# Vector-engine ordering edges between the last PLE gate column block and the following row norm

A Trainium2 kernel in Tile, reviewed for correctness before it was run.

## The reference

~~~python
import jax, jax.numpy as jnp
from jax import lax
import numpy as np
D_MODEL = 1024
BATCH = 1
SEQ = 512
DEPTH = 2
GRID_W = 64
PLE_DIM = 256
HEAD_DIM = 64
ATTN_HEADS = 8
ATTN_KV_HEADS = 2
GLA_HEADS = 4
MLSTM_HEADS = 4
ATTN_WIDTH = ATTN_HEADS * HEAD_DIM
KV_WIDTH = ATTN_KV_HEADS * HEAD_DIM
GLA_WIDTH = GLA_HEADS * HEAD_DIM
MLSTM_WIDTH = MLSTM_HEADS * HEAD_DIM
MIX_WIDTH = ATTN_WIDTH + GLA_WIDTH + MLSTM_WIDTH
GLA_RANK = 16
GLA_TAU = 16.0
CHUNK = 64
Q_BLOCK = 128
ROPE_THETA = 10000.0
ROPE_AXIS_DIM = HEAD_DIM // 2
CONV_W = 3
N_GROUPS = 4
EXPERTS_PER_GROUP = 4
N_EXPERTS = N_GROUPS * EXPERTS_PER_GROUP
TOP_K = 2
D_EXPERT = 512
EPS = 1e-6
NEG = -1e30
IN_SIZES = (ATTN_WIDTH, KV_WIDTH, KV_WIDTH,
            GLA_WIDTH, GLA_WIDTH, GLA_WIDTH, GLA_WIDTH, 2 * GLA_RANK,
            MLSTM_WIDTH, MLSTM_WIDTH, MLSTM_WIDTH, MLSTM_WIDTH, 4 * MLSTM_HEADS)
IN_WIDTH = sum(IN_SIZES)
kernel_name = "hybrid_gqa_gla_mlstm_hiermoe_encoder"
F32 = jnp.float32
def rms_norm(x, g):
    xf = x.astype(F32)
    y = xf * lax.rsqrt(jnp.mean(xf * xf, axis=-1, keepdims=True) + EPS)
    return (y * g.astype(F32)).astype(x.dtype)
def split_cols(z, sizes):
    out, off = [], 0
    for s in sizes:
        out.append(z[..., off:off + s])
        off += s
    return out
def axial_rope_tables(T):
    rows = T // GRID_W
    row = jnp.repeat(jnp.arange(rows, dtype=F32), GRID_W)
    col = jnp.tile(jnp.arange(GRID_W, dtype=F32), rows)
    inv = ROPE_THETA ** (-jnp.arange(0, ROPE_AXIS_DIM, 2, dtype=F32) / ROPE_AXIS_DIM)
    ang_r = row[:, None] * inv[None, :]
    ang_c = col[:, None] * inv[None, :]
    return (jnp.cos(ang_r), jnp.sin(ang_r), jnp.cos(ang_c), jnp.sin(ang_c))
def rotate(xa, cos, sin):
    half = ROPE_AXIS_DIM // 2
    x1, x2 = xa[..., :half], xa[..., half:]
    c = cos[:, None, :]
    s = sin[:, None, :]
    return jnp.concatenate([x1 * c - x2 * s, x2 * c + x1 * s], axis=-1)
def apply_axial_rope(x, tables):
    cr, sr, cc, sc = tables
    xf = x.astype(F32)
    out = jnp.concatenate([rotate(xf[..., :ROPE_AXIS_DIM], cr, sr),
                           rotate(xf[..., ROPE_AXIS_DIM:], cc, sc)], axis=-1)
    return out.astype(x.dtype)
def grouped_query_attention(q, k, v):
    B, T = q.shape[0], q.shape[1]
    nb = T // Q_BLOCK
    G = ATTN_HEADS // ATTN_KV_HEADS
    qb = q.reshape(B, nb, Q_BLOCK, ATTN_KV_HEADS, G, HEAD_DIM).transpose(1, 0, 3, 4, 2, 5)
    kt = k.transpose(0, 2, 1, 3)
    vt = v.transpose(0, 2, 1, 3)
    scale = HEAD_DIM ** -0.5
    def block(qblk):
        s = jnp.einsum('bkgqd,bksd->bkgqs', qblk, kt, preferred_element_type=F32) * scale
        pr = jax.nn.softmax(s, axis=-1).astype(vt.dtype)
        return jnp.einsum('bkgqs,bksd->bkgqd', pr, vt)
    o = lax.map(block, qb)
    return o.transpose(1, 0, 4, 2, 3, 5).reshape(B, T, ATTN_WIDTH)
def gla_causal(q, k, v, la):
    B, H, T, dk = q.shape
    n = T // CHUNK
    q, k, v, la = [a.reshape(B, H, n, CHUNK, a.shape[-1]) for a in (q, k, v, la)]
    b = jnp.cumsum(la, axis=-2)
    b_mid = b[..., CHUNK // 2 - 1:CHUNK // 2, :]
    b_last = b[..., -1:, :]
    mask = jnp.tril(jnp.ones((CHUNK, CHUNK), dtype=bool))
    a = jnp.einsum('bhncd,bhnsd->bhncs', q * jnp.exp(b - b_mid), k * jnp.exp(b_mid - b))
    a = jnp.where(mask, a, 0.0)
    o_intra = jnp.einsum('bhncs,bhnse->bhnce', a, v)
    kv = jnp.einsum('bhncd,bhnce->bhnde', k * jnp.exp(b_last - b), v)
    decay = jnp.exp(b_last[..., 0, :])
    def step(S, inp):
        dec, kvc = inp
        return dec[..., None] * S + kvc, S
    S0 = jnp.zeros((B, H, dk, v.shape[-1]), F32)
    _, S_prev = lax.scan(step, S0, (jnp.moveaxis(decay, 2, 0), jnp.moveaxis(kv, 2, 0)))
    S_prev = jnp.moveaxis(S_prev, 0, 2)
    o_inter = jnp.einsum('bhncd,bhnde->bhnce', q * jnp.exp(b), S_prev)
    return (o_intra + o_inter).reshape(B, H, T, -1)
def mlstm_causal(q, k, v, logi, logf):
    B, H, T, d = q.shape
    n = T // CHUNK
    q, k, v = [a.reshape(B, H, n, CHUNK, d) for a in (q, k, v)]
    logi = logi.reshape(B, H, n, CHUNK)
    b = jnp.cumsum(logf.reshape(B, H, n, CHUNK), axis=-1)
    b_last = b[..., -1]
    g = b_last[..., None] - b + logi
    def step(carry, inp):
        C_s, n_s, m_s = carry
        a_c, g_c, k_c, v_c = inp
        m_new = jnp.maximum(a_c + m_s, jnp.max(g_c, axis=-1))
        w_prev = jnp.exp(a_c + m_s - m_new)
        w_k = jnp.exp(g_c - m_new[..., None])
        C_new = w_prev[..., None, None] * C_s + jnp.einsum('bhc,bhcd,bhce->bhde', w_k, k_c, v_c)
        n_new = w_prev[..., None] * n_s + jnp.einsum('bhc,bhcd->bhd', w_k, k_c)
        return (C_new, n_new, m_new), (C_s, n_s, m_s)
    init = (jnp.zeros((B, H, d, d), F32), jnp.zeros((B, H, d), F32), jnp.full((B, H), NEG, F32))
    xs = (jnp.moveaxis(b_last, 2, 0), jnp.moveaxis(g, 2, 0),
          jnp.moveaxis(k, 2, 0), jnp.moveaxis(v, 2, 0))
    _, (Cp, Np, Mp) = lax.scan(step, init, xs)
    Cp = jnp.moveaxis(Cp, 0, 2)
    Np = jnp.moveaxis(Np, 0, 2)
    Mp = jnp.moveaxis(Mp, 0, 2)
    mask = jnp.tril(jnp.ones((CHUNK, CHUNK), dtype=bool))
    inter = b + Mp[..., None]
    logD = b[..., :, None] - b[..., None, :] + logi[..., None, :]
    logD = jnp.where(mask, logD, NEG)
    m = jnp.maximum(inter, jnp.max(logD, axis=-1))
    w_inter = jnp.exp(inter - m)
    s = jnp.einsum('bhncd,bhnsd->bhncs', q, k) * jnp.exp(logD - m[..., None])
    num = w_inter[..., None] * jnp.einsum('bhncd,bhnde->bhnce', q, Cp) \
        + jnp.einsum('bhncs,bhnse->bhnce', s, v)
    den = w_inter * jnp.einsum('bhncd,bhnd->bhnc', q, Np) + jnp.sum(s, axis=-1)
    h = num / jnp.maximum(jnp.abs(den), jnp.exp(-m))[..., None]
    return h.reshape(B, H, T, d)
def to_heads(a, n_heads):
    B, T = a.shape[0], a.shape[1]
    return a.astype(F32).reshape(B, T, n_heads, HEAD_DIM).transpose(0, 2, 1, 3)
def flip_t(a):
    return jnp.flip(a, axis=2)
def gla_branch(gq, gk, gv, gg, glr, w_dec, b_dec, norm_g):
    B, T = gq.shape[0], gq.shape[1]
    q = to_heads(gq, GLA_HEADS) * HEAD_DIM ** -0.5
    k = to_heads(gk, GLA_HEADS)
    v = to_heads(gv, GLA_HEADS)
    lr = glr.astype(F32)
    wd = w_dec.astype(F32)
    bd = b_dec.astype(F32)
    la_f = to_heads(jax.nn.log_sigmoid(lr[..., :GLA_RANK] @ wd[0] + bd[0]) / GLA_TAU, GLA_HEADS)
    la_b = to_heads(jax.nn.log_sigmoid(lr[..., GLA_RANK:] @ wd[1] + bd[1]) / GLA_TAU, GLA_HEADS)
    o = gla_causal(q, k, v, la_f) \
        + flip_t(gla_causal(flip_t(q), flip_t(k), flip_t(v), flip_t(la_b)))
    o = rms_norm(o.transpose(0, 2, 1, 3), norm_g).reshape(B, T, GLA_WIDTH)
    return (o * jax.nn.silu(gg.astype(F32))).astype(gq.dtype)
def centred_conv(x, w, b):
    T = x.shape[1]
    pad = CONV_W // 2
    xp = jnp.pad(x, ((0, 0), (pad, pad), (0, 0)))
    return sum(xp[:, j:j + T] * w[j] for j in range(CONV_W)) + b
def mlstm_branch(mq, mk, mv, mo, mg, conv_w, conv_b, b_in, b_fg, norm_g):
    B, T = mq.shape[0], mq.shape[1]
    qk = jax.nn.silu(centred_conv(jnp.concatenate([mq, mk], axis=-1), conv_w, conv_b))
    q = to_heads(qk[..., :MLSTM_WIDTH], MLSTM_HEADS)
    k = to_heads(qk[..., MLSTM_WIDTH:], MLSTM_HEADS) * HEAD_DIM ** -0.5
    v = to_heads(mv, MLSTM_HEADS)
    gates = mg.astype(F32).transpose(0, 2, 1)
    Hm = MLSTM_HEADS
    bi = b_in.astype(F32)
    bf = b_fg.astype(F32)
    logi_f = gates[:, 0:Hm] + bi[0][None, :, None]
    logf_f = jax.nn.log_sigmoid(gates[:, Hm:2 * Hm] + bf[0][None, :, None])
    logi_b = gates[:, 2 * Hm:3 * Hm] + bi[1][None, :, None]
    logf_b = jax.nn.log_sigmoid(gates[:, 3 * Hm:4 * Hm] + bf[1][None, :, None])
    h = mlstm_causal(q, k, v, logi_f, logf_f) \
        + flip_t(mlstm_causal(flip_t(q), flip_t(k), flip_t(v), flip_t(logi_b), flip_t(logf_b)))
    h = rms_norm(h.transpose(0, 2, 1, 3), norm_g).reshape(B, T, MLSTM_WIDTH)
    return (h * jax.nn.sigmoid(mo.astype(F32))).astype(mq.dtype)
def hier_moe(h, w_group, b_group, w_router, b_router, w_gate, w_up, w_down):
    B, T, D = h.shape
    t = h.reshape(-1, D)
    gl = (t @ w_group + b_group).astype(F32)
    gi = jnp.argmax(gl, axis=-1)
    g_prob = jnp.take_along_axis(jax.nn.softmax(gl, axis=-1), gi[:, None], axis=-1)
    el = (t @ w_router + b_router).astype(F32).reshape(-1, N_GROUPS, EXPERTS_PER_GROUP)
    el_sel = jnp.take_along_axis(el, gi[:, None, None], axis=1)[:, 0]
    top_v, top_i = lax.top_k(el_sel, TOP_K)
    top_w = jax.nn.softmax(top_v, axis=-1) * g_prob
    eid = gi[:, None] * EXPERTS_PER_GROUP + top_i
    comb = jnp.sum(jax.nn.one_hot(eid, N_EXPERTS, dtype=F32) * top_w[..., None], axis=1)
    y = jnp.zeros((t.shape[0], D), F32)
    for e in range(N_EXPERTS):
        a = jax.nn.silu(t @ w_gate[e]) * (t @ w_up[e])
        y = y + comb[:, e:e + 1] * (a @ w_down[e]).astype(F32)
    return y.astype(h.dtype).reshape(B, T, D)
def setup_inputs(seed: int = 0) -> dict:
    key = jax.random.key(seed)
    ks = jax.random.split(key, 32)
    L = DEPTH
    def nrm(k, shape, scale):
        return jax.random.normal(k, shape, F32) * scale
    def gain(k, shape):
        return 1.0 + 0.02 * jax.random.normal(k, shape, F32)
    return {
        "x": nrm(ks[0], (BATCH, SEQ, D_MODEL), 1.0),
        "p": nrm(ks[1], (DEPTH, BATCH, SEQ, PLE_DIM), 1.0),
        "norm_mix_g": gain(ks[2], (L, D_MODEL)),
        "w_in": nrm(ks[3], (L, D_MODEL, IN_WIDTH), D_MODEL ** -0.5),
        "attn_q_norm_g": gain(ks[4], (L, HEAD_DIM)),
        "attn_k_norm_g": gain(ks[5], (L, HEAD_DIM)),
        "gla_w_decay": nrm(ks[6], (L, 2, GLA_RANK, GLA_WIDTH), GLA_RANK ** -0.5),
        "gla_b_decay": nrm(ks[7], (L, 2, GLA_WIDTH), 0.1),
        "gla_out_norm_g": gain(ks[8], (L, HEAD_DIM)),
        "mlstm_conv_w": nrm(ks[9], (L, CONV_W, 2 * MLSTM_WIDTH), CONV_W ** -0.5),
        "mlstm_conv_b": nrm(ks[10], (L, 2 * MLSTM_WIDTH), 0.02),
        "mlstm_b_input": nrm(ks[11], (L, 2, MLSTM_HEADS), 0.1),
        "mlstm_b_forget": jnp.linspace(3.0, 6.0, MLSTM_HEADS, dtype=F32)
                          + nrm(ks[12], (L, 2, MLSTM_HEADS), 0.1),
        "mlstm_out_norm_g": gain(ks[13], (L, HEAD_DIM)),
        "w_out": nrm(ks[14], (L, MIX_WIDTH, D_MODEL), MIX_WIDTH ** -0.5),
        "norm_ffn_g": gain(ks[15], (L, D_MODEL)),
        "w_group": nrm(ks[16], (L, D_MODEL, N_GROUPS), D_MODEL ** -0.5),
        "b_group": nrm(ks[17], (L, N_GROUPS), 0.01),
        "w_router": nrm(ks[18], (L, D_MODEL, N_EXPERTS), D_MODEL ** -0.5),
        "b_router": nrm(ks[19], (L, N_EXPERTS), 0.01),
        "w_expert_gate": nrm(ks[20], (L, N_EXPERTS, D_MODEL, D_EXPERT), D_MODEL ** -0.5),
        "w_expert_up": nrm(ks[21], (L, N_EXPERTS, D_MODEL, D_EXPERT), D_MODEL ** -0.5),
        "w_expert_down": nrm(ks[22], (L, N_EXPERTS, D_EXPERT, D_MODEL), D_EXPERT ** -0.5),
        "norm_ple_g": gain(ks[23], (L, D_MODEL)),
        "w_ple_gate": nrm(ks[24], (L, D_MODEL, D_MODEL), D_MODEL ** -0.5),
        "w_ple_proj": nrm(ks[25], (L, PLE_DIM, D_MODEL), PLE_DIM ** -0.5),
        "final_norm_g": gain(ks[26], (D_MODEL,)),
    }
def reference(x, p, norm_mix_g, w_in, attn_q_norm_g, attn_k_norm_g, gla_w_decay, gla_b_decay,
              gla_out_norm_g, mlstm_conv_w, mlstm_conv_b, mlstm_b_input, mlstm_b_forget,
              mlstm_out_norm_g, w_out, norm_ffn_g, w_group, b_group, w_router, b_router,
              w_expert_gate, w_expert_up, w_expert_down, norm_ple_g, w_ple_gate, w_ple_proj,
              final_norm_g):
    B, T, _ = x.shape
    rope = axial_rope_tables(T)
    for i in range(DEPTH):
        h = rms_norm(x, norm_mix_g[i])
        z = h @ w_in[i]
        (aq, ak, av, gq, gk, gv, gg, glr, mq, mk, mv, mo, mg) = split_cols(z, IN_SIZES)
        aq = rms_norm(aq.reshape(B, T, ATTN_HEADS, HEAD_DIM), attn_q_norm_g[i])
        ak = rms_norm(ak.reshape(B, T, ATTN_KV_HEADS, HEAD_DIM), attn_k_norm_g[i])
        aq = apply_axial_rope(aq, rope)
        ak = apply_axial_rope(ak, rope)
        av = av.reshape(B, T, ATTN_KV_HEADS, HEAD_DIM)
        attn_out = grouped_query_attention(aq, ak, av)
        gla_out = gla_branch(gq, gk, gv, gg, glr, gla_w_decay[i], gla_b_decay[i],
                             gla_out_norm_g[i])
        ml_out = mlstm_branch(mq, mk, mv, mo, mg, mlstm_conv_w[i], mlstm_conv_b[i],
                              mlstm_b_input[i], mlstm_b_forget[i],
                              mlstm_out_norm_g[i])
        mix = jnp.concatenate([attn_out.astype(x.dtype), gla_out, ml_out], axis=-1)
        x = x + mix @ w_out[i]
        x = x + hier_moe(rms_norm(x, norm_ffn_g[i]), w_group[i], b_group[i], w_router[i],
                         b_router[i], w_expert_gate[i], w_expert_up[i], w_expert_down[i])
        gate = jax.nn.sigmoid(rms_norm(x, norm_ple_g[i]) @ w_ple_gate[i])
        x = x + gate * (p[i] @ w_ple_proj[i])
    return rms_norm(x, final_norm_g)
_drawn_inputs = setup_inputs
def setup_inputs(seed=0):
    import zlib
    import numpy as np
    out = dict(_drawn_inputs(seed))
    spreads = {}
    factors = {'attn_q_norm_g': 8.0,
     'attn_k_norm_g': 6.739,
     'gla_out_norm_g': 3.198,
     'mlstm_conv_b': 2.728,
     'mlstm_b_input': 6.541,
     'mlstm_out_norm_g': 3.214,
     'b_group': 8.0,
     'b_router': 2.736,
     'norm_ple_g': 5.773,
     'final_norm_g': 2.8}
    for name, (base, spread) in spreads.items():
        noise = np.random.default_rng([zlib.crc32(name.encode()), seed]).standard_normal(out[name].shape)
        drawn = base * np.exp(spread * noise) if base else spread * noise
        out[name] = __import__('jax').numpy.asarray(drawn.astype(out[name].dtype))
    for name, factor in factors.items():
        out[name] = (out[name] * factor).astype(out[name].dtype)
    return out
~~~

## The kernel before

This version passed the check below.

Parts that the change does not touch are left out, as marked.

~~~python
import itertools
import numpy as np
import concourse.bass as bass
import concourse.tile as tile
from concourse import mybir
from concourse.ap import dram_disjoint_views
from concourse._compat import with_exitstack
from concourse.masks import make_identity
from contextlib import ExitStack, contextmanager
F32 = mybir.dt.float32
F32R = mybir.dt.float32r
BF16 = mybir.dt.bfloat16
I32 = mybir.dt.int32
AF = mybir.ActivationFunctionType
OP = mybir.AluOpType
AX = mybir.AxisListType
PSUM = bass.MemoryType.PSUM
DRAM = bass.MemoryType.DRAM
T = 512
D = 1024
NT = 4
KD = 8
EPS = 1e-6
BIG = 1e30
CAP, CAPS, NBIG, NFIX = 112, 64, 11, 3
NSLOT = 64
E8O = (15, 12, 11, 10, 5, 6, 7, 8, 9, 13, 14, 1, 4, 3, 0, 2)
QBO = (0, 1, 2, 3, 4, 8, 5, 9, 6, 10, 7, 11, 0, 3, 4, 5, 0, 3, 6, 9, 1, 2, 4, 5, 7, 8, 10, 11)
QAT, QAM = (0, 1, 2, 3, 4, 13, 14, 15), (5, 6, 7, 0, 1, 2, 3, 4)
WOUT = [(0, range(6)), (1, range(6)), (2, range(6)), (3, range(7)), (0, (6,)), (1, (6,)), (2, (6,))]
LTAIL = 1
LTB, LL = 0, 1
GS0 = ()
XA = ()
NM = 10
SQ = ()
W0_, WT, W1, W2 = 24, 3, 0, 22
ND = (0, 1)
TT = (2, 1)
X0, XL = 2, 2
XO = (2, 1)
GT = 2
EU = 1
DA, DB, DC, DD, DE, DF = 14, 2, 2, 3, 1, 1
GZ = "vv"
WW = "ta"
Z2, G2 = 1, 1
NP, NQ, NH, NG, TP = 14, 15, 5, 0, 2
YH = (2, 2, 2, 2)
WG1 = (3, 3, 3)
PREP = 5
LAT = 3
# ... lines 53 to 55 left out
SX, SPR, SY, SW = (0, 1), (2, 3), (4, 5, 6, 8), (13, 14, 15, 9)
NZT, NAT, NPA, NPB, NPC = 5, 6, 16, 12, 4
@with_exitstack
def tile_encoder(ctx: ExitStack, tc: tile.TileContext, A, out):
    nc = tc.nc
    v, s, g, pe = nc.vector, nc.scalar, nc.gpsimd, nc.tensor
    L = A["w_in"].shape[0]
    const = ctx.enter_context(tc.tile_pool(name="const", bufs=1))
    sm = ctx.enter_context(tc.tile_pool(name="sm", bufs=4))
    p8 = [ctx.enter_context(tc.tile_pool(name=f"p8_{i}", bufs=1)) for i in range(4)]
    pg = ctx.enter_context(tc.tile_pool(name="pg", bufs=1))
    dram = ctx.enter_context(tc.tile_pool(name="dram", bufs=1, space=DRAM))
    ph, n8_ = {}, {}
    def mm():
        return ph["mm"].tile([128, 512], F32, name="mm", tag="mm")
    def zb():
        return ph["zb"].tile([128, 512], F32, name="zb", tag="zb")
    def tp():
        return ph["tp"].tile([128, 512], F32, name="tp", tag="tp")
    def t8(name, dt=F32):
        n8_[name] = n8_.get(name, -1) + 1
        i = T8[name][n8_[name] % len(T8[name])]
        return p8[i].tile([128, 2048], dt, name=name, tag=f"t8_{i}")
    def two(pool):
        return lambda name, dt=F32: ph[pool].tile([128, 512], dt, name=name, tag=pool)
    t2, a2, qc = [two(nm) for nm in ("zt", "at", "pc")]
    def qa(name, i, dt=F32):
        return ph[f"pa{i}"].tile([128, 512], dt, name=name, tag=f"pa{i}")
    qn_ = [0]
    def qb(name, dt=F32):
        k = f"pb{QBO[qn_[0]]}"
        qn_[0] += 1
        return ph[k].tile([128, 512], dt, name=name, tag=k)
    def x4(name, pool="x4", dt=F32):
        return ph[pool].tile([128, 1024], dt, name=name, tag=pool)
    turn = [0]
    def e8(name, dt=F32):
        k = E8O[turn[0] % E8]
        turn[0] += 1
        if k == 0:
            return p8[0].tile([128, 2048], dt, name=name, tag="t8_0")
        k = f"e8_{k}"
        return ph[k].tile([128, 2048], dt, name=name, tag=k)
    def t4(name, dt=F32):
        return ph["t4"].tile([128, 1024], dt, name=name, tag="t4")
    def small(name, n, dt=F32, bufs=3, tag=None):
        return sm.tile([128, n], dt, name=name, tag=tag or name, bufs=bufs)
# ... lines 103 to 106 left out
    ident = const.tile([128, 128], F32, name="ident")
    make_identity(nc, ident)
    onesb = const.tile([128, 128], BF16, name="onesb")
    ones_i = v.memset(onesb, 1.0)
    eps_t = const.tile([128, 1], F32, name="eps_t")
    v.memset(eps_t, EPS)
    one_t = const.tile([128, 1], F32, name="one_t")
    v.memset(one_t, 1.0)
    mlo = const.tile([128, 1], F32, name="mlo")
    g.memset(mlo, -1.0)
    g.affine_select(mlo, mlo, [[0, 1]], OP.is_gt, 0.0, base=-96, channel_multiplier=1)
    z1 = const.tile([8, 1], F32, name="z1")
# ... lines 119 to 131 left out
    cs_ = tc.tile_pool(name="cst", bufs=1)
    cst = cs_.__enter__()
    TAU = 1.0 / 16.0
    tT = const.tile([128, 2, 256], F32, name="tT")
    tR = const.tile([128, 2, 128], F32, name="tR")
# ... lines 137 to 146 left out
    mbig = const.tile([128, 2, 128], F32, name="mbig")
    tri(mbig[:, 0, :], BIG, "gt")
    tri(mbig[:, 1, :], BIG, "lt")
    ustr = const.tile([128, 128], BF16, name="ustr")
    uf = cst.tile([128, 128], F32, name="uf")
    tri(uf[:, 0:128], 1.0, "lt")
    v.tensor_copy(ustr, uf[:, 0:128])
    ii = cst.tile([128, 128], I32, name="ii")
    g.iota(ii, [[1, 128]], base=0, channel_multiplier=0)
    iota = const.tile([128, 128], BF16, name="iota")
    v.tensor_copy(iota, ii)
    ti = const.tile([128, 17], I32, name="ti")
    tok = const.tile([128, 17], F32, name="tok")
# ... lines 160 to 164 left out
    io16 = const.tile([128, 16], F32, name="io16")
    v.tensor_copy(io16, ii[:, 0:16])
    tie = const.tile([128, 16], F32, name="tie")
# ... lines 168 to 171 left out
    jlt = const.tile([128, 4, 4], F32, name="jlt")
    g.memset(jlt, 1.0)
    g.affine_select(jlt, jlt, [[1, 4], [-1, 4]], OP.is_gt, 0.0, base=0, channel_multiplier=0)
    rope = const.tile([128, NT, 2, 64], F32, name="rope")
# ... lines 176 to 181 left out
    yd = nc.dram_tensor("yd", (2 * T, D), F32).ap()
    yv = dram_disjoint_views(yd, 17)
    xd = dram.tile([T, D], F32, name="xd")
    wd_ = dram.tile([2, 8, 512], F32, name="wd_")
    st = {"hn": None, "rs": None, "T": None, "wl": None, "m": 0, "pre": None, "other": None, "ln": None, "last": None, "gate": None, "first": None, "loads": [], "n": 99, "ga": None, "h": 0, "w": None, "ones": ones_i}
    st["pre"] = s.preload_act_table_set("natural_log_exp_and_others")
    def order(a, b):
        tc.add_manual_dep(b.ins, a.ins.name, mybir.DependencyInfo(mybir.DependencyClass.NoSync, mybir.DependencyReason.DATA),
                          reason="activation tables")
    def act(out_, in_, func, **kw):
        tab = func in (AF.Exp, AF.Ln)
        if tab and st["pre"] is None:
            st["pre"] = s.preload_act_table_set("natural_log_exp_and_others")
            for k_ in ("other", "last"):
                if st[k_] is not None:
                    order(st[k_], st["pre"])
            st["other"] = None
# ... lines 199 to 203 left out
        elif func in (AF.Silu, AF.Sigmoid):
            if st["ln"] is not None:
                order(st["ln"], i)
            st["ln"], st["pre"], st["other"] = None, None, i
        return i
    def load(src, eng=nc.sync):
# ... lines 210 to 212 left out
        else:
            w = ph["w4"].tile([128, 1024], F32, name="w", tag="w4")
# ... lines 215 to 218 left out
        if NP < st["n"] <= E8 + 1:
            order(st["xd"], i)
        if "e4" not in ph:
            st["m"] += 1
            if st["m"] == NM:
# ... lines 224 to 231 left out
    def split(src, eng="a"):
# ... lines 233 to 236 left out
        lo = ph["e4"].tile([128, 1024], F32R, name="lo", tag="e4") if "e4" in ph else t4("lo", F32R)
        l3 = r3(lo[:, 0:n], a)
        i = act(h3, src, AF.Copy)
        if "e4" not in ph and st["m"] < 5:
            order(st["T"][0], i)
        if st["ga"] is not None:
            order(st["ga"], i)
            st["h"] += 1
            if st["h"] > NH and "e4" in ph:
                order(st["ex"], i)
        i = (g if eng == "g" else v).tensor_tensor(l3, src, h3.bitcast(F32), OP.subtract)
        st["lo"] = i
        if st["gate"] is not None and eng != "g":
            order(st["gate"], i)
        if "e4" not in ph and st["m"] < 5:
            order(st["T"][1], i)
        if st["h"] > NG and eng != "g" and st["w"] is not None:
            order(st["w"], i)
        return h3, l3
    def split_gain(src, gcol):
        a, n = src.shape[1], src.shape[2]
        hi = t4("hi", F32R)
        lo = ph["e4"].tile([128, 1024], F32R, name="lo", tag="e4")
        h3, l3 = r3(hi[:, 0:a * n], a), r3(lo[:, 0:a * n], a)
        for k in range(a):
            j = act(h3[:, k, :], src[:, k, :], AF.Copy, scale=gcol[:, k:k + 1])
            i = v.scalar_tensor_tensor(l3[:, k, :], src[:, k, :], gcol[:, k:k + 1], h3[:, k, :].bitcast(F32), OP.mult, OP.subtract)
            if st["gate"] is not None:
                order(st["gate"][0], j)
                order(st["gate"][1], i)
        st["split"] = i
        return h3, l3
    def warm(n, last, ps=None):
        if n:
            ps = tp() if ps is None else ps
            for _ in range(n):
                i = pe.matmul(ps, onesb, bc(onesb.unsqueeze(1), [128, 4, 128]), start=True, stop=True)
# ... lines 274 to 280 left out
    def hilo(hi, lo, src):
        i = act(hi, src, AF.Copy)
        return i, v.tensor_tensor(lo, src, hi.bitcast(F32), OP.subtract)
    def rstd(dst, ss, n):
        act(dst, ss, AF.Ln, bias=eps_t[:ss.shape[0], :], scale=1.0 / n)
        return act(dst, dst, AF.Exp, scale=-0.5)
    def rstd_v(dst, ss, n):
        h, x, i = small("nh", 1, bufs=2), small("nx", 1, bufs=2), small("ni", 1, I32, bufs=2)
        v.tensor_scalar(h, ss, -0.5 / n, -0.5 * EPS, OP.mult, OP.add)
        v.tensor_scalar(i, h.bitcast(I32), 1, None, OP.logical_shift_right)
        v.tensor_scalar(dst.bitcast(I32), i, -1.0, float(0x5F3759DF + 0x40000000 - 0x00400000), OP.mult, OP.add)
        for _ in range(3):
            v.scalar_tensor_tensor(x, dst, h, dst, OP.mult, OP.mult)
            j = v.scalar_tensor_tensor(dst, x, 1.5, dst, OP.add, OP.mult)
        return j
    def gain(row, n, name, reps=1):
        gt = pg.tile([128, D], F32, name="gain", tag="gain") if n == D else small(name, n, bufs=2)
        i = nc.scalar.dma_start(gt[:, 0:n], row.partition_broadcast(128))
        if n == D and st["first"] is not None:
            order(st["first"], i)
        return gt
    def square(x, ss):
        sq = ph["zt"].tile([128, D], BF16, name="sq", tag="zt")
        return act(sq[:, 0:x.shape[1]], x, AF.Square, accum_out=ss)
    def norm_rows(x, gB, parts=None):
        ss = small("ss", 1)
        rs = small("rs", 1)
        hn = t4("hn")
        if parts is None:
            i = square(x, ss)
            if st["rs"] is not None:
                order(st["rs"], i)
        else:
            v.tensor_tensor(ss, parts[:, 0:1], parts[:, 1:2], OP.add)
        st["rs"] = rstd(rs, ss, D)
        for hs in (slice(0, 512), slice(512, 1024)):
            i = v.scalar_tensor_tensor(hn[:, hs], x[:, hs], rs[:, 0:1], gB[:, hs], OP.mult, OP.mult)
        return hn, i
    def rows_to_T(rows, tb, T_, after=None):
        th, tl = T_[2:]
        for q in range(2):
            ps = tp()
            for k in range(4):
                st["warm"] = pe.transpose(ps[:, k * 128:(k + 1) * 128], rows[:, (4 * q + k) * 128:(4 * q + k + 1) * 128], ident)
            sl = slice(tb * 128, (tb + 1) * 128)
            i = hilo(th[q][:, :, sl], tl[q][:, :, sl], r3(ps, 4))
            if after is not None and after.ins.engine == i[1].ins.engine:
                order(after, i[1])
        return i
    def new_T(alloc):
        th = [r3(alloc("Th", F32R), 4) for _ in range(2)]
        tl = [r3(alloc("Tl", F32R), 4) for _ in range(2)]
        return [th[k // 4][:, k % 4, :] for k in range(8)], [tl[k // 4][:, k % 4, :] for k in range(8)], th, tl
    def wcols(w, c0, n, eng=nc.sync):
        return loads(w[:, c0:c0 + n].rearrange("(k p) n -> p k n", p=128), eng)
    def pieces(raws, n, eng="a", gcol=None):
        step = 1024 // n
        k = 0
        for rw in raws:
            for a in range(0, rw.shape[1], step):
                m = min(step, rw.shape[1] - a)
                if gcol is None:
                    hi, lo = split(rw[:, a:a + m, :], eng)
                else:
# ... lines 345 to 348 left out
    class Dense:
        def __init__(self):
            self.q, self.cur, self.n, self.wait = [], None, 0, []
        def add(self, name, raws, n, steps, gcol=None):
            self.q.append([name, raws, n, steps, None, gcol])
        def prep(self):
            if self.q and self.q[0][4] is None:
                self.q[0][4] = list(pieces(self.q[0][1](), self.q[0][2], gcol=self.q[0][5]))
        def later(self, n, fn):
            self.wait.append([n, fn])
        def __call__(self, n=1):
            while n:
                if self.cur is None:
                    if not self.q:
                        break
                    self.prep()
# ... lines 365 to 375 left out
                for w_ in self.wait:
                    w_[0] -= 1
                while self.wait and self.wait[0][0] <= 0:
                    self.wait.pop(0)[1]()
        def all(self):
            while self.q or self.cur or self.wait:
                if not (self.q or self.cur):
                    self.wait.pop(0)[1]()
                else:
                    self(1)
    def rows_steps(ah, al, ks, evac, by_tb=False):
        nk = len(ks)
        def steps(pc):
            for b_ in range(2):
# ... lines 390 to 394 left out
                for tbs in ([(tb,) for tb in pt] if by_tb else [tuple(pt)]):
                    for k, hi, lo in pc:
                        c = ks[k]
                        for tb in tbs:
                            sl = slice(tb * 128, (tb + 1) * 128)
                            pe.matmul(pt[tb], ah[c][:, sl], hi, start=(k == 0 and (by_tb or tb % 2 == 0)), stop=False, skip_group_check=True)
                            pe.matmul(pt[tb], ah[c][:, sl], lo, start=False, stop=False, skip_group_check=True)
                            pe.matmul(pt[tb], al[c][:, sl], hi, start=False, stop=(k == nk - 1), skip_group_check=True)
                        if k % 2 and k < nk - 1:
                            yield
                    for tb in tbs:
# ... lines 406 to 408 left out
    def cols_steps(ah, al, evac, halves=False):
        def by_half(pc):
            ps = [zb(), zb()]
            for h in range(2):
                ts = slice(256 * h, 256 * h + 256)
                for c in range(2):
                    sl = slice(c * 128, (c + 1) * 128)
                    for k, hi, lo in pc:
                        for n, (w_, x_) in enumerate(((hi, ah), (hi, al), (lo, ah))):
                            pe.matmul(ps[c][:, ts], w_[:, sl], x_[k][:, ts], start=(h == k == n == 0), stop=(k == KD - 1 and n == 2),
                                      skip_group_check=True)
                        if k % 4 == 3 and k < KD - 1:
                            yield
                    if h:
                        evac(c, ps[c])
                    yield
        def steps(pc):
            for c in range(2):
                sl = slice(c * 128, (c + 1) * 128)
                ps = zb()
                for k, hi, lo in pc:
                    mm3(ps, hi[:, sl], lo[:, sl], ah[k], al[k], k == 0, k == KD - 1)
                    if k % 2 and k < KD - 1:
                        yield
                evac(c, ps)
                yield
        return by_half if halves else steps
    def sigmoid_into(dst, x):
        v.tensor_scalar(dst, x, -40.0, None, OP.max)
        act(dst, dst, AF.Exp, scale=-1.0)
        act(dst, dst, AF.Ln, bias=one_t[:, :])
        act(dst, dst, AF.Exp, scale=-1.0)
    def head_norm(y3, o, gate):
        sq = t2("sq2")
        os_ = o if isinstance(o, list) else [(slice(0, 128), o)]
        for p_, o in os_:
            act(r3(sq[p_, 0:256], 4), o, AF.Square)
        ss = small("ss4", 4)
        v.tensor_reduce(ss, r3(sq[:, 0:256], 4), AX.X, OP.add)
        rs = small("rs4", 4)
        rstd(rs, ss, 64)
        for p_, o in os_:
            v.tensor_tensor(y3[p_], o, bc(rs[p_].unsqueeze(2), [p_.stop - p_.start, 4, 64]), OP.mult)
        v.tensor_tensor(y3, y3, gate, OP.mult)
    mh = ml = None
    PAD = {"pad": 16, "pad2": 2048, "pad3": 16896}
    @contextmanager
    def pools(**kw):
        with ExitStack() as es:
            for nm, n in kw.items():
                sp = dict(space=PSUM) if nm in ("mm", "zb", "tp") else {}
                ph[nm] = es.enter_context(tc.tile_pool(name=nm, bufs=n, **sp))
                if nm in PAD:
                    ph[nm].tile([128, PAD[nm]], F32, name=nm, tag=nm)
            yield
            for nm in kw:
                del ph[nm]
    def first_load(l, alloc):
        raw, hi, lo = r3(alloc(0), 8), r3(alloc(1, F32R), 8), r3(alloc(2, F32R), 8)
        src = A["w_in"][l][:, 768:1024].rearrange("(k p) n -> p k n", p=128)
        for q in range(2):
            nc.sync.dma_start(raw[:, 4 * q:4 * q + 4], src[:, 4 * q:4 * q + 4])
        return raw, hi, lo
    def first_split(raw, hi, lo, after=None):
        for q in range(2):
            ks = slice(4 * q, 4 * q + 4)
            i = hilo(hi[:, ks], lo[:, ks], raw[:, ks])
            if after is not None:
                order(after[0], i[0])
                order(after[1], i[1])
        return [(k, hi[:, k, :], lo[:, k, :]) for k in range(KD)]
    def norm_mix(l, X, ss=None, mid=None):
        gB = gain(A["norm_mix_g"][l], D, "gain")
        T_ = new_T(t8)
        hn = []
        for tb in range(NT + ND[min(l, 1)]):
            if tb < NT:
                hn.append(norm_rows(X[tb], gB, ss if ss is None else ss[:, 2 * tb:2 * tb + 2]))
            tb -= ND[min(l, 1)]
            if tb >= 0:
                st["T"] = rows_to_T(hn[tb][0], tb, T_)
                if l == 0 and tb < NT - 1:
                    warm(WT, st["warm"], zb())
            if tb == 2 and mid is not None:
                w1 = mid(st["T"])
        if l:
            for tb in range(NT):
                nc.gpsimd.dma_start(xd[tb * 128:(tb + 1) * 128, :], X[tb])
            return T_
        return T_, w1
    def mixers(l, T_, wgq):
        nonlocal mh, ml
        w_in = A["w_in"][l]
        qn_[0] = 0
        x4s = ExitStack()
        x4s.enter_context(pools(x4=M4))
        th, tl = T_[0], T_[1]
        mh, ml = [None] * 8, [None] * 8
        st["m"] = 2
        WDR, WBH = [{"t": t2, "a": a2}[c] for c in WW]
        wst = t2("wst")
        wsr, wsg = wst[:, 0:256], wst[:, 256:384]
# ... lines 511 to 532 left out
        for nm, sc in (("attn_q_norm_g", 0.125), ("attn_k_norm_g", 1.0)):
# ... lines 534 to 542 left out
            g.tensor_tensor(t4_, rope, bc(r3(gq, 2).unsqueeze(1), [128, NT, 2, 64]), OP.mult)
            rt.append(t4_)
        dense = Dense()
        def rows(name, c0, evac):
# ... lines 547 to 595 left out
        GI = a2("GI")
# ... lines 597 to 606 left out
        PK = a2("PK")
        g.memset(PK, 0.0)
        for d_ in range(2):
# ... lines 610 to 615 left out
            w_ = a2("w_")
            v.tensor_tensor_scan(rv(w_[0:8, :]), rv(u_[0:8, :]), rv(u_[0:8, :]), -BIG, OP.max, OP.max)
            g.tensor_copy(PK[32 * d_:32 * d_ + 8, :], u_[0:8, :])
            v.tensor_tensor(PK[64 + 32 * d_:72 + 32 * d_, :], b_[0:8, :], w_[0:8, :], OP.add)
# ... lines 620 to 629 left out
        def rotary(src, n, tab, tb):
            sq = t2("sqr")
            act(sq[:, 0:n * 64], src, AF.Square)
            ss = small("ssr", 8)
            v.tensor_reduce(ss[:, 0:n], r3(sq[:, 0:n * 64], n), AX.X, OP.add)
            rs = small("rsr", 8)
            rstd(rs[:, 0:n], ss[:, 0:n], 64)
            qn = t2("qn")
            q3 = r3(qn[:, 0:n * 64], n)
            v.tensor_tensor(q3, src, bc(rs[:, 0:n].unsqueeze(2), [128, n, 64]), OP.mult)
            qr3 = r3(sq[:, 0:n * 64], n)
            qx = qn[:, 0:n * 64].rearrange("p (n x h e) -> p n x h e", n=n, x=2, h=2)
# ... lines 642 to 708 left out
        QS, KH, KL = [], [], []
        def ev_m(cb):
            def evac(j, ps):
# ... lines 712 to 715 left out
                v.scalar_tensor_tensor(y[:, 0:511], ps[:, 1:512], cw[:, 8 + c:9 + c], y[:, 0:511], OP.mult, OP.add)
                sg = t2("sg")
                sigmoid_into(sg, y)
                v.tensor_tensor(y, y, sg, OP.mult)
                hi, lo = t2("yh", F32R), t2("yl", F32R)
                act(hi, y, AF.Copy)
                v.tensor_tensor(lo, y, hi.bitcast(F32), OP.subtract)
                for i in range(2):
                    src = [t_[64 * i:64 * i + 64, :].bitcast(F32) for t_ in (hi, lo)]
                    if cb == 0:
                        QS.append(qb("QS", F32R))
                        for r in range(2):
                            nc.sync.dma_start(QS[-1][64 * r:64 * r + 64, :].bitcast(F32), src[r])
                    else:
                        for dst, s_ in ((KH, src[0]), (KL, src[1])):
                            dst.append(qb("KS", F32R))
                            for r in range(2):
                                nc.sync.dma_start(dst[-1][64 * r:64 * r + 64, :].bitcast(F32), s_)
# ... lines 734 to 736 left out
        v1 = ph["v1"].tile([128, NT * 4 * 65], F32, name="v1", tag="v1").rearrange("p (t h e) -> p t h e", t=NT, h=4)
        g.memset(v1[:, :, :, 64:65], 1.0)
        rows("z mv", 2336, lambda tb, ps: act(v1[:, tb, :, 0:64], r3(ps, 4), AF.Copy))
        def ev_mo(tb, ps):
            nonlocal smo
            if tb == 0:
                smo = r3(x4("smo", "hs"), 4)
            sigmoid_into(smo[:, tb, :], ps)
            g.tensor_tensor(r3(smo[:, tb, :], 4), r3(smo[:, tb, :], 4), bc(mng[:, 0:64].unsqueeze(1), [128, 4, 64]), OP.mult)
# ... lines 746 to 773 left out
        def gla1_c(tb, hp):
# ... lines 775 to 786 left out
            act(E23, pb.rearrange("p (h c t) -> p h c t", h=2, c=2)[:, :, 1, :], AF.Exp, scale=-1.0)
            hs = slice(2 * hp, 2 * hp + 2)
            nf = min(2, 7 - 2 * tb)
            g.tensor_copy(D03[0:64, hs, 2 * tb + 1:2 * tb + 1 + nf], E14[0:64, :, 0, 63:64 * nf:64])
            b0 = 1 if tb == 0 else 0
            g.tensor_copy(D03[64:128, hs, 2 * tb - 1 + b0:2 * tb + 1], E14[64:128, :, 0, 64 * b0:128:64])
            kz = a2("kz")
            kz4 = kz.rearrange("p (c h t) -> p c h t", c=2, h=2)
# ... lines 795 to 874 left out
        AT = {}
        def at_score(j):
# ... lines 877 to 887 left out
            P = a2("P")
# ... lines 889 to 894 left out
        def at_turn(j):
            if not 0 <= j < 32:
                return
            P = AT[j]
# ... lines 899 to 901 left out
            PT = AT[j] = a2("PT")
# ... lines 903 to 918 left out
        ML = {}
# ... lines 920 to 926 left out
        def ml_score(u):
# ... lines 928 to 935 left out
            Dt = ph["dt"].tile([128, 640], F32, name="Dt", tag="dt")
# ... lines 937 to 948 left out
        def ml_value(u):
# ... lines 950 to 976 left out
            HS = ML["H"]
# ... lines 978 to 998 left out
        def last_prep():
# ... lines 1000 to 1013 left out
            V = small("V", 40, F32R, bufs=1)
            hilo(V[:, 0:20], V[:, 20:40], wv[:, 0:20])
            return hi[:, 0, :], lo[:, 0, :], V
        XT = {}
# ... lines 1018 to 1116 left out
        X = load_x(xd if l else A["x"], nc.sync, t8)
# ... lines 1118 to 1140 left out
    def moe(l, X, rsx, lg3):
# ... lines 1142 to 1148 left out
        XE = t8("XE")
# ... lines 1150 to 1193 left out
        def rows():
            V = t2("V1")[:, 0:192].bitcast(BF16).rearrange("p (j c e) -> p j c e", j=N8, c=3)
# ... lines 1196 to 1199 left out
        def places():
            O = r3(t2("OH").bitcast(BF16), N8)
# ... lines 1202 to 1204 left out
        def parts():
            V = t2("V2")[:, 0:192].bitcast(BF16).rearrange("p (j i e) -> p j i e", j=N8, i=3)
# ... lines 1207 to 1234 left out
        OH = places()
# ... lines 1236 to 1297 left out
        rp, rps = small("rp16", 16, bufs=1), small("rps", 16, bufs=1)
        V2 = parts()
        YE = []
        def gather(ixc, n, m=CAP):
            xe = XE[0:m, (n % 2) * D:(n % 2) * D + D]
            if n > 1 or m > CAP:
                if n == 2 and Z2:
                    act(xe, bc(one_t[0:m], [m, D]), AF.Copy, scale=0.0)
                else:
# ... lines 1307 to 1310 left out
            if n > G2:
                order(st["parts"], st["got"])
            if n == 2:
                st["sc"] = st["got"]
            return xe
        def scale(xe, m=CAP, after=None):
            i = v.tensor_tensor(xe, xe, gB[0:m], OP.mult)
            if after is not None:
                order(after, i)
        class Expert:
# ... lines 1321 to 1335 left out
            def gate_up(self, i):
# ... lines 1337 to 1341 left out
                if u % 2 == 0:
                    wv_ = self.w(("w_expert_gate", "w_expert_up")[c]).rearrange("(k p) n -> p k n", p=128)
                    self.rw = W0 if self.n == c == u == 0 else load(wv_[:, 2 * u:2 * u + 4, :])
                hi, lo = split(self.rw[:, u % 2 * 2:u % 2 * 2 + 2, :], "g" if self.n == 0 and (c, u) in GS0 else "a")
                for j in range(2):
                    k = 2 * u + j
# ... lines 1348 to 1364 left out
            def down(self, k):
                if k == 0:
                    self.py = [p_[0:self.m] for p_ in (zb(), zb())]
                if k not in self.rd:
                    self.load_down(k)
                hi, lo = split(self.rd[k], "a")
                for half in range(2):
                    hs = slice(half * 512, half * 512 + 512)
                    mm3(self.py[half], self.ah[:, k, :], self.al[:, k, :], hi[:, 0, hs], lo[:, 0, hs], k == 0, k == 3)
            def store(self, both=False):
                if not YE:
                    YE.append(t8("YE"))
                ye = YE[0][0:self.m, self.n % 2 * D:self.n % 2 * D + D]
                act(ye[:, 0:512], self.py[0], AF.Copy)
# ... lines 1379 to 1384 left out
        class Small(Expert):
# ... lines 1386 to 1413 left out
            def down(self, k):
                if k == 0:
                    py = zb()
                    self.py = [py[64 * h:64 * h + 64] for h in range(2)]
                if k not in self.rd:
                    self.load_down(k)
                for h in range(2):
# ... lines 1421 to 1425 left out
        def ple_prep(pr, pw3):
# ... lines 1427 to 1440 left out
            return pTh, pTl, ph_, pl_
        def ple_rows(PR, tbs, pTh, pTl, ph_, pl_):
            for tb in tbs:
                sl = slice(tb * 128, (tb + 1) * 128)
                for half in range(2):
                    hs = slice(half * 512, half * 512 + 512)
                    ps = mm()
                    for k in range(2):
                        mm3(ps, pTh[:, k, sl], pTl[:, k, sl], ph_[:, k, hs], pl_[:, k, hs], k == 0, k == 1)
                    act(PR[tb][:, hs], ps, AF.Copy)
        GA = 2
        EX = []
        def fetch(e):
# ... lines 1454 to 1458 left out
            else:
                pv = nc.values_load(pi[0:1, e:e + 1], engines=[mybir.EngineType.SP], min_val=0, max_val=15)
                w_ = lambda nm: A[nm][l][bass.DynSlice(pv, 1)].rearrange("o k n -> (o k) n")
            EX.append((Expert if e < NBIG else Small)(e, w_, gather(ic, e, m), iys[:, e:e + 1], rps[:, e:e + 1], m))
        for e in range(GA):
            fetch(e)
# ... lines 1465 to 1468 left out
        for e in range(16):
# ... lines 1470 to 1488 left out
            for u in range(4):
                cur.gate_up(4 + u)
                if u == (1 if e < NBIG else 3):
                    cur.silu()
                if e == 0 and u == EU:
                    EX[1].x_T()
                    EX[1].x_split(0)
# ... lines 1496 to 1498 left out
            for k in range(4):
                if prev:
                    prev.down(k)
                if 0 < e < 15 and k in (0, 1):
                    EX[e + 1].x_split(k)
                if k == 2:
# ... lines 1505 to 1517 left out
        PR = []
        for i in SPR:
            turn[0] = s0 + i
            PR.append(e8("PR"))
        PR = [PR[tb // 2][:, (tb % 2) * D:(tb % 2) * D + D] for tb in range(NT)]
        gcp = small("gcp", 8, bufs=1)
        order(st["wl"], nc.sync.dma_start(gcp, A["norm_ple_g"][l].rearrange("(k p) -> p k", p=128)))
        wg = []
        turn[0] = s0 + SW[0]
        wg.append(wcols(A["w_ple_gate"][l], 0, 256))
        X = []
        def load_rows(tb):
            nonlocal x_
            if tb % 2 == 0:
                turn[0] = s0 + SX[tb // 2]
                x_ = e8("X")
            X.append(x_[:, (tb % 2) * D:(tb % 2) * D + D])
            return nc.sync.dma_start(X[tb], xd[tb * 128:(tb + 1) * 128, :])
        x_ = None
# ... lines 1537 to 1541 left out
        with tc.If(cnt > 0):
            with tc.For_i(0, 4) as r_:
                O = places()
                V = rows()
                number(ix, to_rows(V, O, 0), 0)
                number(iy, to_rows(V, O, 1), 1)
                act(rp, to_parts(parts(), O), AF.Copy)
                v.tensor_scalar(pk_, pk_, -128.0, None, OP.add)
                with tc.For_i(0, 16) as e_:
# ... lines 1551 to 1578 left out
        Y = []
        for tb in range(NT):
            while len(X) < NT and tb == XL:
                order(i, load_rows(len(X)))
            turn[0] = s0 + SY[tb]
            Y.append(r3(e8("Y"), 2))
            nh = YH[tb]
            for h in range(nh):
                hs = slice(h * D // nh, (h + 1) * D // nh)
                i = nc.sync.dma_start(Y[tb][:, :, hs], yd.rearrange("(k t p) d -> t p k d", k=2, p=128)[tb][:, :, hs])
            for cq in range(1, 4):
                if tb == WG1[cq - 1]:
                    turn[0] = s0 + SW[cq]
                    wg.append(wcols(A["w_ple_gate"][l], cq * 256, 256))
                    order(i, st["loads"][-1])
        st["sig"] = s.preload_act_table_set("sigmoid_and_others")
        order(body, st["sig"])
        order(st["last"], st["sig"])
        ple_rows(PR, range(NT), *ple)
        st["gate"] = None
        T_ = new_T(t8)
        ss = small("ssp", NT, bufs=1)
        rs = small("rsp", NT, bufs=1)
        dense = Dense()
        for cq in range(4):
            dense.add("ple", lambda cq=cq: wg[cq], 256,
                      rows_steps(T_[0], T_[1], range(8), lambda *a, cq=cq: evac(cq, *a), by_tb=cq in (0, 3)), gcp)
        dense.prep()
        lo_ = []
        for tb in range(NT):
            nh = YH[tb]
            for h in range(nh):
                hs = slice(h * D // nh, (h + 1) * D // nh)
                for k in range(2):
                    c = k * NT + tb
                    i = v.scalar_tensor_tensor(X[tb][:, hs], Y[tb][:, k, hs], wr[:, c:c + 1], X[tb][:, hs], OP.mult, OP.add)
                    order(st["split"], i)
                    if tb >= XO[h]:
                        order(lo_[tb - XO[h]], i)
            i = rows_to_T(X[tb], tb, T_)
            lo_.append(i[1])
            order(i[0], square(X[tb], ss[:, tb:tb + 1]))
            rstd_v(rs[:, tb:tb + 1], ss[:, tb:tb + 1], D)
            if tb == GT:
                st["gate"] = i
        ssn = small("ssn", 2 * NT, bufs=1)
        def evac(cq, tb, ps):
            cs = slice(cq * 256, cq * 256 + 256)
            sg = t2("sgp")
            if cq == 3:
                v.tensor_scalar(sg[:, 0:256], ps, rs[:, tb:tb + 1], -40.0, OP.mult, OP.max)
                act(sg[:, 0:256], sg[:, 0:256], AF.Exp, scale=-1.0)
                act(sg[:, 0:256], sg[:, 0:256], AF.Ln, bias=one_t[:, :])
                act(sg[:, 0:256], sg[:, 0:256], AF.Exp, scale=-1.0)
            else:
                i = act(sg[:, 0:256], ps, AF.Sigmoid, scale=rs[:, tb:tb + 1])
                order(st["sig"], i)
                if cq == tb == 0:
                    st["first"] = i
            v.tensor_tensor(sg[:, 0:256], sg[:, 0:256], PR[tb][:, cs], OP.mult)
            v.tensor_tensor(X[tb][:, cs], X[tb][:, cs], sg[:, 0:256], OP.add)
            if cq > 1:
                n0, n1 = ((0, 768), (768, 1024))[cq - 2]
                i = square(X[tb][:, n0:n1], ssn[:, 2 * tb + cq - 2:2 * tb + cq - 1])
        dense(34)
        st["gate"] = None
        w1 = None
        if l + 1 < L:
            def alloc(n, dt=F32):
                turn[0] = s0 + 12 + n
                return e8("w1", dt)
            w1 = first_split(*first_load(l + 1, alloc))
        dense.all()
        return X, ssn, w1
    MIX = dict(zb=2, mm=5, tp=1, zt=NZT, at=NAT, v1=1, pc=NPC, w4=NW4, t4=N4, **{f"pb{i}": 1 for i in range(NPB)},
               **{f"pa{i}": 1 for i in range(NPA)})
    MOE = dict(mm=4, zb=2, tp=2, zt=E2, t4=H4, e4=E4, pad=1, **{f"e8_{i}": 1 for i in sorted(E8O) if i})
    with pools(mm=4, zb=2, tp=2, pad3=1, w1_0=1, w1_1=1, w1_2=1, zt=E2, t4=H4, **{f"e8_{i}": 1 for i in E8O[0:2]}):
        st["warm"] = warm(W0_, st["ones"])
        X = load_x(A["x"], nc.sync, e8)
        w1 = first_load(0, lambda n, dt=F32: ph[f"w1_{n}"].tile([128, 2048], dt, name="w1", tag=f"w1_{n}"))
        T_, w1 = norm_mix(0, X, mid=lambda i: first_split(*w1, after=i))
        for c_, nm in enumerate(("rope_c", "rope_s")):
            nc.scalar.dma_start(rope[:, :, c_, :], A[nm].rearrange("(t p) f -> p t f", p=128))
    for l in range(L):
        with pools(**MIX):
            X, rs, lg3 = mixers(l, T_, w1)
        turn[0] = 0
        with pools(**MOE):
            X, ss, w1 = moe(l, X, rs, lg3)
            if l + 1 < L:
                T_ = norm_mix(l + 1, X, ss)
            else:
                gB = gain(A["final_norm_g"], D, "gain")
                for tb in range(NT):
                    hn, _i = norm_rows(X[tb], gB, ss[:, 2 * tb:2 * tb + 2])
                    for hs in (slice(0, 512), slice(512, 1024)):
                        nc.sync.dma_start(out[tb * 128:(tb + 1) * 128, hs], hn[:, hs])
def rope_tables():
    ad, gw = 32, 64
    t = np.arange(T)
    inv = np.power(np.float32(10000.0), -(np.arange(0, ad, 2, dtype=np.float32) / np.float32(ad))).astype(np.float32)
    cs, sn = [], []
    for pos in (t // gw, t % gw):
        ang = pos.astype(np.float32)[:, None] * inv[None, :]
        c, s_ = np.cos(ang).astype(np.float32), np.sin(ang).astype(np.float32)
        cs += [c, c]
        sn += [-s_, s_]
    return np.concatenate(cs, 1), np.concatenate(sn, 1)
_INS = ["x", "p", "norm_mix_g", "w_in", "attn_q_norm_g", "attn_k_norm_g", "gla_w_decay", "gla_b_decay",
        "gla_out_norm_g", "mlstm_conv_w", "mlstm_conv_b", "mlstm_b_input", "mlstm_b_forget",
        "mlstm_out_norm_g", "w_out", "norm_ffn_g", "w_group", "b_group", "w_router", "b_router",
        "w_expert_gate", "w_expert_up", "w_expert_down", "norm_ple_g", "w_ple_gate", "w_ple_proj",
        "final_norm_g"]
def kernel(**inputs):
    import concourse.bacc as _bacc
    from concourse.bass_utils import run_bass_kernel_spmd as _run
    nc = _bacc.Bacc("TRN2", target_bir_lowering=False, num_devices=1)
    host = {name: np.ascontiguousarray(inputs[name]) for name in _INS}
    batch = host["x"].shape[0]
# ... lines 1699 to 1702 left out
    for name, a in host.items():
        arrays[f"in_{name}_dram"] = a
        args[name] = nc.dram_tensor(f"in_{name}_dram", a.shape, mybir.dt.from_np(a.dtype), kind="ExternalInput").ap()
    out = nc.dram_tensor("out_0_dram", (T, D), F32, kind="ExternalOutput").ap()
# ... lines 1707 to 1711 left out
~~~

## The change

The change steers the Vector queue at the end of each layer. It records the three Vector instructions of every `cq == 3` gate evacuation in `GQ`. It then adds NoSync edges so that the clamp for row block 1 issues ahead of the multiply for row block 0, and so that each first-half `norm_rows` product takes its place behind the add of the next row block and the clamp of the one after, where these exist. The aim is to fill the wait on the Exp/Ln/Exp chain and keep the norm from delaying the remaining gate work. The arithmetic is unchanged.

~~~diff
--- before.py
+++ after.py
@@ -301,9 +301,9 @@
         return gt
     def square(x, ss):
         sq = ph["zt"].tile([128, D], BF16, name="sq", tag="zt")
         return act(sq[:, 0:x.shape[1]], x, AF.Square, accum_out=ss)
-    def norm_rows(x, gB, parts=None):
+    def norm_rows(x, gB, parts=None, tb=None):
         ss = small("ss", 1)
         rs = small("rs", 1)
         hn = t4("hn")
         if parts is None:
@@ -314,9 +314,15 @@
             v.tensor_tensor(ss, parts[:, 0:1], parts[:, 1:2], OP.add)
         st["rs"] = rstd(rs, ss, D)
         for hs in (slice(0, 512), slice(512, 1024)):
             i = v.scalar_tensor_tensor(hn[:, hs], x[:, hs], rs[:, 0:1], gB[:, hs], OP.mult, OP.mult)
+            if tb is not None and hs.start == 0:
+                for j in GQ[tb + 1:tb + 2]:
+                    order(j[2], i)
+                for j in GQ[tb + 2:tb + 3]:
+                    order(j[0], i)
         return hn, i
+    GQ = []
     def rows_to_T(rows, tb, T_, after=None):
         th, tl = T_[2:]
         for q in range(2):
             ps = tp()
@@ -482,9 +488,9 @@
         T_ = new_T(t8)
         hn = []
         for tb in range(NT + ND[min(l, 1)]):
             if tb < NT:
-                hn.append(norm_rows(X[tb], gB, ss if ss is None else ss[:, 2 * tb:2 * tb + 2]))
+                hn.append(norm_rows(X[tb], gB, ss if ss is None else ss[:, 2 * tb:2 * tb + 2], tb if l else None))
             tb -= ND[min(l, 1)]
             if tb >= 0:
                 st["T"] = rows_to_T(hn[tb][0], tb, T_)
                 if l == 0 and tb < NT - 1:
@@ -1621,23 +1627,28 @@
             rstd_v(rs[:, tb:tb + 1], ss[:, tb:tb + 1], D)
             if tb == GT:
                 st["gate"] = i
         ssn = small("ssn", 2 * NT, bufs=1)
+        GQ.clear()
         def evac(cq, tb, ps):
             cs = slice(cq * 256, cq * 256 + 256)
             sg = t2("sgp")
             if cq == 3:
-                v.tensor_scalar(sg[:, 0:256], ps, rs[:, tb:tb + 1], -40.0, OP.mult, OP.max)
+                GQ.append([v.tensor_scalar(sg[:, 0:256], ps, rs[:, tb:tb + 1], -40.0, OP.mult, OP.max)])
                 act(sg[:, 0:256], sg[:, 0:256], AF.Exp, scale=-1.0)
                 act(sg[:, 0:256], sg[:, 0:256], AF.Ln, bias=one_t[:, :])
                 act(sg[:, 0:256], sg[:, 0:256], AF.Exp, scale=-1.0)
             else:
                 i = act(sg[:, 0:256], ps, AF.Sigmoid, scale=rs[:, tb:tb + 1])
                 order(st["sig"], i)
                 if cq == tb == 0:
                     st["first"] = i
-            v.tensor_tensor(sg[:, 0:256], sg[:, 0:256], PR[tb][:, cs], OP.mult)
-            v.tensor_tensor(X[tb][:, cs], X[tb][:, cs], sg[:, 0:256], OP.add)
+            j = v.tensor_tensor(sg[:, 0:256], sg[:, 0:256], PR[tb][:, cs], OP.mult)
+            i = v.tensor_tensor(X[tb][:, cs], X[tb][:, cs], sg[:, 0:256], OP.add)
+            if cq == 3:
+                GQ[tb] += [j, i]
+                if tb == 1:
+                    order(GQ[1][0], GQ[0][1])
             if cq > 1:
                 n0, n1 = ((0, 768), (768, 1024))[cq - 2]
                 i = square(X[tb][:, n0:n1], ssn[:, 2 * tb + cq - 2:2 * tb + cq - 1])
         dense(34)
@@ -1670,9 +1681,9 @@
                 T_ = norm_mix(l + 1, X, ss)
             else:
                 gB = gain(A["final_norm_g"], D, "gain")
                 for tb in range(NT):
-                    hn, _i = norm_rows(X[tb], gB, ss[:, 2 * tb:2 * tb + 2])
+                    hn, _i = norm_rows(X[tb], gB, ss[:, 2 * tb:2 * tb + 2], tb)
                     for hs in (slice(0, 512), slice(512, 1024)):
                         nc.sync.dma_start(out[tb * 128:(tb + 1) * 128, hs], hn[:, hs])
 def rope_tables():
     ad, gw = 32, 64
~~~

## The check

The check is the build for the chip, then a run in the instruction-level simulator with its race detector on. The run must end, and the outputs must be finite and agree with the reference within bounds. The ways it can end:

A. it passes
B. a data race: two accesses to the same memory (SBUF, PSUM or DRAM) that nothing orders, a PSUM bank conflict among them
C. a semaphore race: a wait that different increments can meet, or an increment or clear that is not ordered with a wait and can change what the wait sees
D. deadlock or hang: instructions wait on each other for ever, whether the build finds the cycle, the simulator stops, or the run times out
E. NaN or inf turns up in an output or on the way
F. wrong values: finite, but they differ from the reference by more than the check allows
G. a read of memory that was never written or still holds another tile's data, or an access out of bounds
H. the build refuses the kernel: no space, an operand or instruction that the hardware rules do not allow, or a check of the builder such as low-precision accumulation
I. the chip stops the program with an error

## The review, before the run

The change adds no data movement and alters no operand. The risk is therefore in the new edges. `order(a, b)` makes `b` follow `a`, as its older uses show, for example `order(st["sig"], i)`.

**Edges in `norm_rows`.** The first-half product for `tb` follows `GQ[tb+1][2]` and `GQ[tb+2][0]`. `dense.all()` runs before `moe` returns, so all four entries are traced by then and these edges point from earlier to later code. The slices `GQ[tb + 1:tb + 2]` and `GQ[tb + 2:tb + 3]` are empty past the end. Layer 0's first norm passes `None`, and `GQ.clear()` runs once per layer. No cq 3 evacuation needs the norm's `hn`. These edges are safe.

**Edge `order(GQ[1][0], GQ[0][1])`.** This one runs backward: an instruction of the tb 0 evacuation must wait for one traced in the tb 1 evacuation. Data alone allows it. The clamp for tb 1 needs only its PSUM columns and `rs`, and the matmuls of tb 1 do not need tb 0's multiply. Slots must be checked too.

- The clamp `GQ[1][0]` is the first write of tb 1's `sg`. `sg = t2("sgp")` is a tile of pool `zt`, tag `zt`.
- `square` allocates `ph["zt"].tile([128, D], BF16, name="sq", tag="zt")`, which is the same pool and tag.
- For cq 3, each evacuation takes an `sgp` tile and then, under `if cq > 1`, a `sq` tile. The tag's first-write order is sgp(0), sq(0), sgp(1), sq(1), and so on.
- For cq 3, `n0, n1` is (768, 1024). So sq(0) is written by a Square that reads `X[0][:, 768:1024]`, exactly the columns that `GQ[0][2]` writes.
- `GQ[0][2]` reads the `sg` that `GQ[0][1]` writes.

Tiles of one tag receive their first write in code order, so sgp(1) cannot get its slot before sq(0) has been written. That gives the chain:

1. `GQ[1][0]` waits for the first write of sq(0), by tag order.
2. The Square into sq(0) waits for `GQ[0][2]`, by data in X.
3. `GQ[0][2]` waits for `GQ[0][1]`, by data in sg.
4. `GQ[0][1]` waits for `GQ[1][0]`, by the new edge.

This is a closed cycle. The value of `E2` is not shown, but it does not matter: a free slot does not let sgp(1) pass sq(0). The first layer already contains the cycle, and the scheduler should find it while building. Before the change, the clamp of tb 1 simply followed sq(0), with no edge back.

**Could evacuation order avoid it?** cq 3 uses `by_tb=True`, so row blocks are evacuated one at a time. `GQ[tb] += [j, i]` also relies on the order 0, 1, 2, 3. The whole body for tb 0, including `square`, is traced before the body for tb 1.

**Checked and found safe.**
- Python scope: `GQ` is bound before any call and is only mutated. `j` and `i` are local, and `norm_rows` still returns the second-half product.
- PSUM: the pairing of two 256-column blocks and the start flags are unchanged.
- Races and semaphores: existing data dependencies remain, and the new edges only constrain Vector-to-Vector order.
- Numerics: the clamp, Exp/Ln/Exp and accumulated squares are the same instructions with the same operands.
- Uninitialised reads and bounds: no access pattern changed.
- Activation tables: the order of table loads is untouched.

The place deserving least trust is `order(GQ[1][0], GQ[0][1])`, set against the shared `zt` tag. The change passes only if the scheduler lets a later tile of the tag take a free slot ahead of an earlier one.

Chances: A 15%, B 1%, C 1%, D 79%, E 0.5%, F 1%, G 0.5%, H 2%, I 0%.

Forecast: D.

## The result

The version deadlocked.

~~~text
DeadlockException: Deadlock detected!
Tile w_8822 (needed by I-8823, InstDMACopy from kernel.py::218) is waiting for a slot of tag 'w4' of pool 'w4' (bufs=3); all of that tag's slots are held by w_8725, w_8727, w_8820.
Tile gain_12622 (needed by I-12623, InstDMACopy from kernel.py::298) is waiting for a slot of tag 'gain' (without tag= or offset=, a tile's tag is its name) of pool 'pg' (bufs=1); all of that tag's slots are held by gain_8299.
If the tiles on a line above must be live at the same time, raise bufs= for their tag or give some of them another tag.
  line 1718, in kernel: with tile.TileContext(nc) as tc:
~~~

## The repair

A later version passed the same check. Against the failing version:

~~~diff
--- before.py
+++ after.py
@@ -1624,39 +1624,45 @@
             i = rows_to_T(X[tb], tb, T_)
             lo_.append(i[1])
             order(i[0], square(X[tb], ss[:, tb:tb + 1]))
             rstd_v(rs[:, tb:tb + 1], ss[:, tb:tb + 1], D)
             if tb == GT:
                 st["gate"] = i
         ssn = small("ssn", 2 * NT, bufs=1)
         GQ.clear()
         def evac(cq, tb, ps):
-            cs = slice(cq * 256, cq * 256 + 256)
-            sg = t2("sgp")
+            sg = t2("sgp")[:, 0:256]
             if cq == 3:
-                GQ.append([v.tensor_scalar(sg[:, 0:256], ps, rs[:, tb:tb + 1], -40.0, OP.mult, OP.max)])
-                act(sg[:, 0:256], sg[:, 0:256], AF.Exp, scale=-1.0)
-                act(sg[:, 0:256], sg[:, 0:256], AF.Ln, bias=one_t[:, :])
-                act(sg[:, 0:256], sg[:, 0:256], AF.Exp, scale=-1.0)
+                GQ.append([v.tensor_scalar(sg, ps, rs[:, tb:tb + 1], -40.0, OP.mult, OP.max)])
+                act(sg, sg, AF.Exp, scale=-1.0)
+                act(sg, sg, AF.Ln, bias=one_t[:, :])
+                act(sg, sg, AF.Exp, scale=-1.0)
             else:
-                i = act(sg[:, 0:256], ps, AF.Sigmoid, scale=rs[:, tb:tb + 1])
+                i = act(sg, ps, AF.Sigmoid, scale=rs[:, tb:tb + 1])
                 order(st["sig"], i)
                 if cq == tb == 0:
                     st["first"] = i
-            j = v.tensor_tensor(sg[:, 0:256], sg[:, 0:256], PR[tb][:, cs], OP.mult)
-            i = v.tensor_tensor(X[tb][:, cs], X[tb][:, cs], sg[:, 0:256], OP.add)
+            if cq == 3 and tb == 0:
+                st["sg"] = sg
+                return
+            if cq == 3 and tb == 1:
+                gated(cq, 0, st["sg"])
+                order(GQ[1][0], GQ[0][1])
+            gated(cq, tb, sg)
+        def gated(cq, tb, sg):
+            cs = slice(cq * 256, cq * 256 + 256)
+            j = v.tensor_tensor(sg, sg, PR[tb][:, cs], OP.mult)
+            i = v.tensor_tensor(X[tb][:, cs], X[tb][:, cs], sg, OP.add)
             if cq == 3:
                 GQ[tb] += [j, i]
-                if tb == 1:
-                    order(GQ[1][0], GQ[0][1])
             if cq > 1:
                 n0, n1 = ((0, 768), (768, 1024))[cq - 2]
-                i = square(X[tb][:, n0:n1], ssn[:, 2 * tb + cq - 2:2 * tb + cq - 1])
+                square(X[tb][:, n0:n1], ssn[:, 2 * tb + cq - 2:2 * tb + cq - 1])
         dense(34)
         st["gate"] = None
         w1 = None
         if l + 1 < L:
             def alloc(n, dt=F32):
                 turn[0] = s0 + 12 + n
                 return e8("w1", dt)
             w1 = first_split(*first_load(l + 1, alloc))
         dense.all()
~~~

## Which parts matter

Each of these was run through the same check:

- only the part of the repair at lines 1645 to 1653 (from `j = v.tensor_tensor(sg[:, 0:256], sg[:, 0:256], PR[tb][:, cs], OP.mult`) of the failing version: was refused by the build ("AssertionError: tensor_tensor free size mismatch: AP[0] has 512 elements per partition, AP[2] has 256 elements per partition /   line 412, in steps: evac(tb, pt[tb]) /   line 1611, in <lambda>: rows_steps(T_[0], T_[1], range(8), lambda *a, cq=cq: evac(cq, *a), by_tb=cq in (0, 3)), gcp)")

## Why

The cause is this edge, which points backward in code order:

`if tb == 1: order(GQ[1][0], GQ[0][1])`

It makes the multiply of row block 0 wait for the clamp of row block 1. In the code, row block 0's whole evacuation comes first: clamp, Exp/Ln/Exp, multiply, add, then `square`. Only after it comes row block 1's `sg = t2("sgp")` and its clamp.

Both `sgp` and the Square's scratch tile `sq` use pool and tag `zt`. In the cq 3 evacuations the tag's order of first writes is therefore sgp(0), sq(0), sgp(1), sq(1). Tiles of one tag are first written in that order, so the clamp of block 1, which first writes sgp(1), comes after the Square that first writes sq(0).

That Square reads `X[0][:, 768:1024]`, the columns that block 0's add has just written. The add reads the `sg` that block 0's multiply writes. With the new edge, the multiply waits for the clamp of block 1, and the circle is closed. No slot count opens it.

The tool names the stalled followers. `w4` belongs to `MIX` and not to `MOE`, so the `w` tiles belong to a mixer phase. The numbers of those tiles lie between `gain_8299` and `gain_12622`. This fits the gain of layer 1's `norm_mix`, loaded but unread because its products wait behind the `GQ` instructions. The first weights of layer 1's mixers then fill all three `w4` slots and cannot be used. This reading is inferred from pools and numbers.

In both lines of the message the holders have lower numbers than the waiter, which fits ordinary prefetches held up by stuck readers. `zt` is not listed, which fits a block by order and not by lack of slots. Raising `bufs` for `w4` or `gain` would therefore not reach the cause (not run).

The repair changes the code order. For cq 3 and block 0, `evac` stores `st["sg"] = sg` and returns after the exponentials. For block 1, after that block's clamp and exponentials are traced, it calls `gated(cq, 0, st["sg"])` and then sets the same edge. The order of first writes becomes sgp(0), sgp(1), sq(0), sq(1). The clamp of block 1 now precedes the multiply of block 0 in the code, so the edge points forward. It is kept and the version passes, so this is a cure.

The rest of the repair is tidying: slicing `sg` once, moving `cs` into `gated`, and dropping `i =` before `square`. The slice at the top is needed by the new text of `gated`. The partial run kept the 512-column `sg` and was refused for 512 against 256 elements per partition. That run says nothing about the deadlock.

The edges added in `norm_rows` are unchanged in the repaired version, which passes, so they do not cause the deadlock by themselves.

The evidence does not separate the tag-order cycle from a scheduler that cannot honour any backward edge, since the repair removes both. Giving `sgp` its own tag with at least two slots while keeping the backward edge would tell them apart (not run). A smaller candidate repair is to delete the edge set under `if tb == 1` (not run); the version before the change passed without it, though also without the `norm_rows` edges.

## On a chip

The exception arises while the kernel is built, at `with tile.TileContext(nc) as tc:`, so no program exists that could run on a chip. This rests on the tool message; nothing shown tells what hardware would do with such an order.

## The review in hindsight

The review forecast D and named the line that the repair works around. The deciding step was asking which first write comes before the first write of `sgp(1)`. The data dependencies alone allow the backward edge. The shared tag puts `sq(0)` in between, and that tile's Square reads the columns that the held-back multiply feeds.

It was also right to set `E2` aside: the message lists no shortage of `zt`. Its clearing of the `norm_rows` edges is borne out by the repaired version, which keeps them and passes.

One limit remains. The review gave tag order as the only mechanism, and the runs do not exclude that the scheduler fails on a backward edge for another reason.

## What to carry to other kernels

When a manual ordering edge makes an instruction wait for one that stands later in the code, list the first writes of every tile tag on both sides before trusting the data dependencies. A scratch tile sharing a tag with the working tile can close a cycle whatever its number of slots. If two instructions that do not depend on each other's data are to swap, trace them in the wanted order so that the edge points forward, as the passing version does. A deadlock message may name only stalled prefetches, so compare pools and numbers before raising `bufs`.
